# A change to a kernel

A Trainium2 kernel in Tile. Each change is traced through the code before it is run; then its result is given, and at the end why.

## The inputs

From the reference program:

~~~python
D_MODEL = 1024
BATCH = 1
SEQ = 1024
DEPTH = 2
GRID_W = 64
CTX_LEN = 256
N_EVEN = (DEPTH + 1) // 2
N_ODD = DEPTH // 2
D_FF = 4 * D_MODEL
N_MOD = 6
EPS = 1e-6
F32 = jnp.float32
MLA_HEADS = 8
MLA_NOPE = 64
MLA_ROPE = 32
MLA_V = 64
MLA_QK = MLA_NOPE + MLA_ROPE
MLA_Q_RANK = 3 * D_MODEL // 8
MLA_KV_RANK = D_MODEL // 4
ROPE_THETA = 10000.0
Q_BLOCK = 128
GLA_HEADS = 4
GLA_DK = 64
GLA_DV = 128
GLA_GATE_RANK = 16
GLA_GATE_NORM = 16.0
GLA_CHUNK = 64
GDN_HEADS = 8
GDN_DK = 64
GDN_DV = 128
GDN_CONV = 3
GDN_CHUNK = 64
EVEN_SPLITS = (MLA_Q_RANK, MLA_KV_RANK, MLA_ROPE,
               GLA_HEADS * GLA_DK, GLA_HEADS * GLA_DK, GLA_HEADS * GLA_DV, GLA_HEADS * GLA_DV,
               2 * GLA_GATE_RANK)
EVEN_IN = 2240
MIX_WIDTH = MLA_HEADS * MLA_V + GLA_HEADS * GLA_DV
GDN_QKV = 2 * GDN_HEADS * GDN_DK + GDN_HEADS * GDN_DV
ODD_SPLITS = (GDN_QKV, GDN_HEADS * GDN_DV, 2 * GDN_HEADS, 2 * GDN_HEADS)
ODD_IN = 3104
GDN_WIDTH = GDN_HEADS * GDN_DV
def setup_inputs(seed: int = 0) -> dict:
    key = jax.random.key(seed)
    ks = iter(jax.random.split(key, 40))
    nrm = lambda shape, scale: jax.random.normal(next(ks), shape, F32) * scale
    gain = lambda shape: 1.0 + 0.05 * jax.random.normal(next(ks), shape, F32)
    d = D_MODEL
    dt = jnp.exp(jax.random.uniform(next(ks), (N_ODD, 2, GDN_HEADS), F32, np.log(1e-3), np.log(1e-1)))
    return {
        "x": nrm((BATCH, SEQ, d), 1.0),
        "c": nrm((BATCH, d), 1.0),
        "ctx": nrm((BATCH, CTX_LEN, d), 1.0),
        "c_ctx": nrm((d,), 1.0),
        "ada_w": nrm((DEPTH, d, N_MOD * d), 0.5 * d ** -0.5),
        "ada_b": nrm((DEPTH, N_MOD * d), 0.02),
        "norm1_w": gain((DEPTH, d)),
        "norm2_w": gain((DEPTH, d)),
        "mlp_w1": nrm((DEPTH, d, D_FF), d ** -0.5),
        "mlp_w2": nrm((DEPTH, D_FF, d), D_FF ** -0.5),
        "even_w_in": nrm((N_EVEN, d, EVEN_IN), d ** -0.5),
        "mla_q_norm": gain((N_EVEN, MLA_Q_RANK)),
        "mla_w_uq": nrm((N_EVEN, MLA_Q_RANK, MLA_HEADS * MLA_QK), MLA_Q_RANK ** -0.5),
        "mla_kv_norm": gain((N_EVEN, MLA_KV_RANK)),
        "mla_w_ukv": nrm((N_EVEN, MLA_KV_RANK, MLA_HEADS * (MLA_NOPE + MLA_V)), MLA_KV_RANK ** -0.5),
        "gla_gate_up": nrm((N_EVEN, 2, GLA_GATE_RANK, GLA_HEADS * GLA_DK), GLA_GATE_RANK ** -0.5),
        "gla_gate_bias": nrm((N_EVEN, 2, GLA_HEADS * GLA_DK), 0.1),
        "gla_o_norm": gain((N_EVEN, GLA_DV)),
        "even_w_out": nrm((N_EVEN, MIX_WIDTH, d), MIX_WIDTH ** -0.5),
        "gdn_w_in": nrm((N_ODD, d, ODD_IN), d ** -0.5),
        "gdn_conv_w": nrm((N_ODD, GDN_CONV, GDN_QKV), GDN_CONV ** -0.5),
        "gdn_a_log": jnp.log(jax.random.uniform(next(ks), (N_ODD, 2, GDN_HEADS), F32, 1.0, 16.0)),
        "gdn_dt_bias": dt + jnp.log(-jnp.expm1(-dt)),
        "gdn_o_norm": gain((N_ODD, GDN_DV)),
        "gdn_w_out": nrm((N_ODD, GDN_WIDTH, d), GDN_WIDTH ** -0.5),
        "final_norm": gain((d,)),
    }
def setup_inputs(seed=0):
    import zlib
    import numpy as np
    out = dict(_drawn_inputs(seed))
    spreads = {}
    factors = {'ctx': 2.806,
     'c_ctx': 2.895,
     'mla_q_norm': 8.0,
     'mla_w_uq': 3.226,
     'mla_kv_norm': 8.0,
     'gla_gate_bias': 8.0,
     'gla_o_norm': 7.385,
     'gdn_o_norm': 27.253,
     'norm2_w': 3.581}
    for name, (base, spread) in spreads.items():
        noise = np.random.default_rng([zlib.crc32(name.encode()), seed]).standard_normal(out[name].shape)
        drawn = base * np.exp(spread * noise) if base else spread * noise
        out[name] = jnp.asarray(drawn.astype(out[name].dtype))
    for name, factor in factors.items():
        out[name] = (out[name] * factor).astype(out[name].dtype)
    return out
~~~

## The kernel

This version passes the check below. Parts that the changes do not touch are left out, as marked.

~~~python
from contextlib import ExitStack
import numpy as np
import concourse.bass as bass
import concourse.tile as tile
from concourse import mybir
from concourse._compat import with_exitstack
F32 = mybir.dt.float32
F32R = mybir.dt.float32r
I32 = mybir.dt.int32
AF = mybir.ActivationFunctionType
ALU = mybir.AluOpType
AX = mybir.AxisListType
PSUM = bass.MemoryType.PSUM
DRAM = bass.MemoryType.DRAM
D = 1024
KD = D // 128
LAT = 1024
CTX = 256
T = LAT + CTX
NT = T // 128
NTL = LAT // 128
# ... lines 22 to 24 left out
BLOCKS = [(0, 512), (512, 512), (1024, 256)]
# ... lines 26 to 28 left out
def hybrid_backbone(ctx: ExitStack, tc: tile.TileContext, a, out, taps=None):
    nc = tc.nc
    taps = taps or {}
    V, S, G, PE = nc.vector, nc.scalar, nc.gpsimd, nc.tensor
    def pool(stack, name, bufs=1, **kw):
        return stack.enter_context(tc.tile_pool(name=name, bufs=bufs, reuse_waits="tile", **kw))
# ... lines 35 to 48 left out
    def pump(us):
        for it in list(lanes):
            gen, w = it
            t = us * w
            while t > 0:
# ... lines 54 to 58 left out
                if d is None:
# ... lines 60 to 64 left out
    def complete(gen):
        run(gen)
        lanes[:] = [it for it in lanes if it[0] is not gen]
    def run(gen):
        while True:
            try:
                next(gen)
            except StopIteration as e:
                return e.value
    def lane(gen, weight=1.0, front=False):
        lanes.insert(0 if front else len(lanes), (gen, weight))
        return gen
    cc = const.tile([128, KD, 2], F32, name="cc")
    nc.sync.dma_start(out=cc, in_=a["cc"])
    ident = const.tile([128, 128], F32, name="ident")
    nc.sync.dma_start(out=ident, in_=a["ident"])
    ones = const.tile([128, 1], F32, name="ones")
    V.memset(ones, 1.0)
    nw = const.tile([128, 5, KD], F32, name="nw")
# ... lines 84 to 86 left out
    sc = const.tile([128, KD, 2], F32, name="sc")
    S.activation(out=sc, in_=cc, func=AF.Silu)
    S.preload_act_table_set("natural_log_exp_and_others")
    mod = [modp.tile([128, 48, 2], F32, name=f"mod{l}") for l in range(2)]
    A1 = [modp.tile([128, KD, 2], F32, name=f"A1{l}") for l in range(2)]
    A2 = [modp.tile([128, KD, 2], F32, name=f"A2{l}") for l in range(2)]
    def ada_lane(l, mods, cols, wpool, accpool, ppool, ptag, wait=1):
        nj = cols // 128
        for m in mods:
            for u in range(m * D // cols, (m + 1) * D // cols):
                acc = [accpool.tile([128, cols], F32, name=f"acc{c}") for c in range(2)]
                for k in range(KD):
                    w = wpool.tile([128, cols], F32, name="adaw", tag="adaw")
                    nc.sync.dma_start(out=w, in_=a["adaw"][l, k * 128:(k + 1) * 128, u * cols:(u + 1) * cols])
                    for c in range(2):
                        if k == 0:
                            V.tensor_scalar(out=acc[c], in0=w, scalar1=sc[:, k, c:c + 1], scalar2=None, op0=ALU.mult)
                        else:
                            V.scalar_tensor_tensor(out=acc[c], in0=w, scalar=sc[:, k, c:c + 1], in1=acc[c], op0=ALU.mult, op1=ALU.add)
                        yield 0.1 + cols / 960
                for _ in range(wait):
                    yield None
                pt = ppool.tile([128, nj, 2], F32, name="adat", tag=ptag)
                for j in range(nj):
                    for c in range(2):
                        PE.matmul(pt[:, j, c:c + 1], acc[c][:, j * 128:(j + 1) * 128], ones, start=True, stop=True)
                us = slice(u * nj, (u + 1) * nj)
                V.tensor_tensor(out=mod[l][:, us, :], in0=pt, in1=adab[:, l, us].unsqueeze(2).to_broadcast([128, nj, 2]), op=ALU.add)
# ... lines 115 to 132 stand in the diff
            ada_scales(0, 0, slice(4 * half, 4 * half + 4))
    def ada_scales(l, which, ks=slice(0, KD)):
        dst, nrow, m = ((A1[l], l, 1), (A2[l], 2 + l, 4))[which]
        for c in range(2):
            V.scalar_tensor_tensor(out=dst[:, ks, c], in0=mod[l][:, m * 8 + ks.start:m * 8 + ks.stop, c], scalar=1.0, in1=nw[:, nrow, ks],
                                   op0=ALU.add, op1=ALU.mult)
    def split(src, hi, lo, lo_eng, hi_scale=None):
        if hi_scale is None:
            S.copy(out=hi, in_=src)
        else:
            S.activation(out=hi, in_=src, func=AF.Copy, scale=hi_scale)
        lo_eng.tensor_tensor(out=lo, in0=src, in1=hi.bitcast(F32), op=ALU.subtract)
    def load_w(src, wp, n=1024, wbufs=None, eng=None, sp=None):
        st = (sp or wp).tile([128, n], F32, name="wst", tag="wst", **({"bufs": wbufs} if wbufs else {}))
        nc.sync.dma_start(out=st, in_=src)
        hi = wp.tile([128, n], F32R, name="whi", tag="whi")
        lo = wp.tile([128, n], F32R, name="wlo", tag="wlo")
        split(st, hi, lo, eng or G)
        return hi, lo
    def mm3(ps, hi_w, lo_w, hi_x, lo_x, first, last):
        PE.matmul(ps, hi_w, hi_x, start=first, stop=False)
        PE.matmul(ps, hi_w, lo_x, start=False, stop=False)
        PE.matmul(ps, lo_w, hi_x, start=False, stop=last)
    def group(ps, n, nk, w, x, rate, every=1e9):
        t = 0.0
        for k in range(nk):
            mm3(ps[:, :n], *w(k), *x(k), k == 0, k == nk - 1)
# ... lines 160 to 163 left out
    def colk(w, k, m=None):
        return tuple(x[:, k * 128:(k + 1) * 128] for x in w)
# ... lines 166 to 169 left out
        V.tensor_scalar(out=m, in0=ssq, scalar1=-0.5 / (dim * g2), scalar2=-0.5 * EPS / g2, op0=ALU.mult, op1=ALU.add)
        V.tensor_scalar(out=s0, in0=m.bitcast(I32), scalar1=-0.5, scalar2=1597463007.0 - 2.0 ** 22 - 2.0 ** 30, op0=ALU.mult, op1=ALU.add)
        V.tensor_scalar(out=m2, in0=m, scalar1=3.375, scalar2=None, op0=ALU.mult)
        r = s0.bitcast(F32)
        V.tensor_tensor(out=t, in0=r, in1=r, op=ALU.mult)
        V.tensor_tensor(out=t, in0=t, in1=m, op=ALU.mult)
        V.scalar_tensor_tensor(out=t, in0=t, scalar=5.0 / 3.0, in1=t, op0=ALU.add, op1=ALU.mult)
        V.scalar_tensor_tensor(out=y, in0=t, scalar=1.25, in1=r, op0=ALU.add, op1=ALU.mult)
        V.tensor_tensor(out=t, in0=y, in1=y, op=ALU.mult)
        V.tensor_tensor(out=t, in0=t, in1=m2, op=ALU.mult)
        V.scalar_tensor_tensor(out=y, in0=t, scalar=2.25, in1=y, op0=ALU.add, op1=ALU.mult)
        return y
    def rsqrt_pool(p, ssq, n, dim):
        m, t, u, y = (p.tile([128, n], F32, name=x, tag=x) for x in ("rp_m", "rp_t", "rp_u", "rp_y"))
        s0 = p.tile([128, n], I32, name="rp_s", tag="rp_s")
        G.tensor_scalar(out=m, in0=ssq, scalar1=-0.5 / dim, scalar2=-0.5 * EPS, op0=ALU.mult, op1=ALU.add)
        G.tensor_scalar(out=s0, in0=m.bitcast(I32), scalar1=-0.5, scalar2=1597463007.0 - 2.0 ** 22 - 2.0 ** 30, op0=ALU.mult, op1=ALU.add)
        r = s0.bitcast(F32)
        for _ in range(3):
# ... lines 189 to 194 left out
    def stat_lane(hs, c0, n, tp, small, pp, ptag, dim, inc=False, engs=(V, G)):
        acc = []
        for i, h in enumerate(hs):
            sq = tp.tile([128, 512], F32, name="sq", tag="t")
            S.activation(out=sq[:, :n], in_=h[:, c0:c0 + n], func=AF.Square)
            if len(acc) < (1 if inc else 2) or (inc and i == len(hs) - 1):
                acc.append(sq)
            else:
                x = acc[0 if inc else i % 2]
                engs[i % 2].tensor_tensor(out=x[:, :n], in0=x[:, :n], in1=sq[:, :n], op=ALU.add)
            yield 0.4
        for _ in range(2 if inc else 1):
            yield None
        nt = n // 128
        st = pp.tile([128, 512], F32, name="st", tag=ptag)
        last = None
        for t in range(nt):
            for i, x in enumerate(acc):
                last = after(PE.matmul(st[:, t:t + 1], x[:, t * 128:(t + 1) * 128], ones, start=(i == 0), stop=(i == len(acc) - 1)), last)
        r = rsqrt_small(small, st[:, :nt], nt, dim)
        yield 1.2
        return r
    def spread(r, nt, pp, ptag):
        rb = pp.tile([128, 512], F32, name="rb", tag=ptag)
# ... lines 219 to 224 left out
    def norm_lane(hs, c0, n, A, B, dst, tp, small, pp, ptag, r=None, inc=False, rb=None, ks=range(KD)):
# ... lines 226 to 229 left out
        if rb is None:
            rb = spread(r, n // 128, pp, ptag)
# ... lines 232 to 245 left out
    class Act:
# ... lines 247 to 252 left out
        def at(self, k, c0, n):
            b = max(x for x in self.t if x <= c0)
            return tuple(self.t[b][i][k][:, c0 - b:c0 - b + n] for i in (1, 2))
# ... lines 256 to 268 left out
    small_t = keep.tile([128, T], F32, name="small_t")
    cq = [keep.tile([128, T], F32, name=f"cq{i}") for i in range(3)]
    ckv = [keep.tile([128, T], F32, name=f"ckv{i}") for i in range(2)]
# ... lines 272 to 276 left out
    ADAW = 1.3
    gla = {}
    def gla_gates(g):
        for h in range(4):
# ... lines 281 to 285 left out
                ps = g.pp.tile([128, 512], F32, name="ps", tag="p")
# ... lines 287 to 324 left out
            for t0 in (0, 4, 8):
                m = min(4, NT - t0)
                pt = g.pp.tile([128, 4, 128], F32, name="pt", tag="p")
# ... lines 328 to 411 left out
    def gla_tail(g, h, o, ssq):
        r = rsqrt_small(g.sm, ssq, NT, 128)
        V.tensor_tensor(out=o, in0=o, in1=r.unsqueeze(2).to_broadcast([128, NT, 128]), op=ALU.mult)
# ... lines 415 to 418 left out
        for (c0, n) in BLOCKS:
            gs = g.sb.tile([128, 512], F32, name="gs", tag="gtb", bufs=3)
            nc.sync.dma_start(out=gs[:, :n], in_=d_gs[h][:, c0:c0 + n])
            pt = g.pp.tile([128, 512], F32, name="pt", tag="p")
            for i in range(n // 128):
                PE.transpose(pt[:, i * 128:(i + 1) * 128], o[:, c0 // 128 + i, :], ident)
            V.scalar_tensor_tensor(out=gs[:, :n], in0=pt[:, :n], scalar=g.on, in1=gs[:, :n], op0=ALU.mult, op1=ALU.mult)
# ... lines 426 to 430 left out
    def gla_start():
# ... lines 432 to 435 left out
        g.pp = pool(gst, "gpp", 4, space=PSUM, side="right")
# ... lines 437 to 448 left out
        lane(gla_gates(g), 2.0)
        lane(gla_main(g), 2.0)
    with ExitStack() as e1:
        ap_ = pool(e1, "a0")
        a0 = Act()
        a0.add(ap_, "a0", BLOCKS)
        wp = pool(e1, "w0", 2)
        pp = pool(e1, "pp1", 4, space=PSUM)
        def dense0(chunks, blocks, rate=0.6, every=1e9, between=None, ws=None):
            ws = ws or [load_w(a["ewT"][m], wp) for m, _ in chunks]
            for b, (c0, n) in enumerate(blocks):
                for w, (_, dst) in zip(ws, chunks):
                    ps = pp.tile([128, 512], F32, name="ps", tag="p")
                    group(ps, n, KD, lambda k: colk(w, k), lambda k: a0.at(k, c0, n), rate, every)
                    dst(c0, n, ps)
                if between:
                    between(b)
        evp = pool(e1, "evd", 2)
        def to_dram(dst, func=None):
            def f(c0, n, ps):
                t = evp.tile([128, 512], F32, name="evt", tag="evt")
                if func is None:
# ... lines 471 to 475 left out
        def to_sb(dst):
            return lambda c0, n, ps: S.copy(out=dst[:, c0:c0 + n], in_=ps[:, :n])
        with ExitStack() as e2:
            xp = pool(e2, "x0")
            tmp = pool(e2, "tmp0", 5)
            small = pool(e2, "sm0", 2)
            xs = [xp.tile([128, T], F32, name=f"x{k}") for k in range(KD)]
            def load_x(b):
                c0, n = BLOCKS[b]
                for k in range(KD):
                    nc.sync.dma_start(out=xs[k][:, c0:c0 + n], in_=a["xT"][k * 128:(k + 1) * 128, c0:c0 + n])
            def norm0(b, **kw):
                c0, n = BLOCKS[b]
                return norm_lane(xs, c0, n, A1[0], mod[0][:, 0:8, :], lambda k: a0.at(k, c0, n), tmp, small, pp, "p", **kw)
            c0, n = BLOCKS[0]
# ... lines 491 to 523 stand in the diff
            dense0(first, BLOCKS[2:], 0.8, 1.6, None, ws0)
        with ExitStack() as e2:
            aw = pool(e2, "aw1", 5, side="right")
            ac = pool(e2, "ac1", 2, side="right")
            ada = lane(ada_lane(0, (2, 3, 4), 512, aw, ac, pp, "p", 2), ADAW)
            wn = pool(e2, "wn0", 1)
            def dense_N(dst):
                his, los = [], []
                for q in range(4):
                    st = wp.tile([128, 1024], F32, name="wst", tag="wst")
# ... lines 534 to 536 left out
                    split(st, hi.rearrange("p a b -> p (a b)"), lo.rearrange("p a b -> p (a b)"), G)
                    his.append(hi)
                    los.append(lo)
                for t in range(NT):
                    ps = pp.tile([128, 512], F32, name="ps", tag="p")
                    for k in range(KD):
                        hx, lx = a0.at(k, t * 128, 128)
# ... lines 544 to 546 left out
                        PE.matmul(ps, lx, hw, start=False, stop=(k == KD - 1))
                    dst(t, ps)
                    pump(4.5)
            dense0([(2, to_dram(d_gq[1]))], BLOCKS, 0.9)
            dense0([(4, to_dram(d_gk[1]))], BLOCKS, 0.9)
            def gv_out(t, ps):
                v = evp.tile([128, 512], F32, name="evt", tag="evt")
                S.copy(out=v, in_=ps)
                nc.sync.dma_start(out=d_gv[t * 128:(t + 1) * 128, :], in_=v)
            dense_N(gv_out)
            complete(ada)
# ... lines 558 to 561 left out
            st = pp.tile([128, 512], F32, name="ps", tag="p")
# ... lines 563 to 570 left out
        def latent_lane(j, hs, w0, dim):
# ... lines 572 to 575 left out
            for (c0, n) in BLOCKS:
                rb = pp.tile([128, 512], F32, name="ps", tag="p")
                for t in range(n // 128):
                    PE.matmul(rb[:, t * 128:(t + 1) * 128], r[:, c0 // 128 + t:c0 // 128 + t + 1].to_broadcast([128, 128]), ident,
                              start=True, stop=True)
                for i, x in enumerate(hs):
                    xb = x[:, c0:c0 + n]
                    V.scalar_tensor_tensor(out=xb, in0=xb, scalar=mn_w[:, w0 + i:w0 + i + 1], in1=rb[:, :n], op0=ALU.mult, op1=ALU.mult)
                    yield 0.6
        def latent(j, i, hs):
            def f(c0, n, ps):
                S.copy(out=hs[i][:, c0:c0 + n], in_=ps[:, :n])
                sq = evp.tile([128, 512], F32, name="evt", tag="evt")
                S.activation(out=sq[:, :n], in_=ps[:, :n], func=AF.Square)
                lane(lat_stat(j, i, c0, n, sq), front=True)
            dense0([((5, 8)[j] + i, f)], BLOCKS, 0.8, 1.6)
            if i == len(hs) - 1:
                pump(0.1)
                pump(0.1)
                lane(latent_lane(j, hs, (0, 3)[j], (384, 256)[j]))
        for i in range(4):
            dense0([(10 + i, to_dram(d_gs[i], AF.Silu))], BLOCKS, 0.8, 1.6)
            gla["gs", i] = True
            for j, c, hs in (((1, 0, ckv),), ((1, 1, ckv),), ((0, 0, cq), (0, 1, cq), (0, 2, cq)), ())[i]:
                latent(j, c, hs)
    if "gq" in taps:
        for nm, dd in (("gq", d_gq), ("gk", d_gk)):
# ... lines 603 to 614 stand in the diff
            ps = pp.tile([128, 512], F32, name="S", tag=tag)
            for k in range(kt):
                mm3(ps[:, :n], hi[:, k * 128:(k + 1) * 128], lo[:, k * 128:(k + 1) * 128],
                    xh[k][:, c0:c0 + n], xl[k][:, c0:c0 + n], k == 0, k == kt - 1)
            yield c0, n, ps[:, :n]
    with ExitStack() as e2:
        rp = pool(e2, "rope")
        cosT = rp.tile([128, LAT], F32, name="cosT")
        sinT = rp.tile([128, LAT], F32, name="sinT")
        nc.scalar.dma_start(out=cosT, in_=a["cosT"])
# ... lines 625 to 635 stand in the diff
            if c0 < LAT:
                V.tensor_tensor(out=kp, in0=small_t[0:32, cs], in1=cosT[0:32, cs], op=ALU.mult)
                V.tensor_tensor(out=k2, in0=small_t[32:64, cs], in1=sinT[32:64, cs], op=ALU.mult)
                G.tensor_tensor(out=kp, in0=kp, in1=k2, op=ALU.add)
            else:
                G.tensor_copy(out=kp, in_=small_t[0:32, cs])
            kph, kpl = (tmp.tile([32, 512], F32R, name=x, bufs=1)[:, :n] for x in ("kph", "kpl"))
            split(kp, kph, kpl, G)
            G.dma_start(out=d_kp[0][:, cs], in_=kph)
            G.dma_start(out=d_kp[1][:, cs], in_=kpl)
        for t in range(NT):
            ps = pp.tile([128, 512], F32, name="pv", tag="p")
            x0 = slice(t * 128, (t + 1) * 128)
            for k in range(2):
                wvh, wvl = wv[k]
                PE.matmul(ps, ckh[k][:, x0], wvh, start=(k == 0), stop=False)
# ... lines 652 to 658 stand in the diff
            wpe = [load_w(a["uq"][4 + g + 2 * i], wp, 384, eng=V) for i in range(2)]
            for (c0, n, p1), (_, _, p2) in zip(*(proj(0, "uq", 3, cqh, cql, w, pp, "p") for w in wpe)):
                pef = tmp.tile([128, 512], F32, name="pef")
                pes = tmp.tile([128, 512], F32, name="pes")
                peh = tmp.tile([128, 512], F32R, name="peh")
                pel = tmp.tile([128, 512], F32R, name="pel")
                if c0 < LAT:
                    V.tensor_tensor(out=pef[:, :n], in0=p1, in1=cosT[:, c0:c0 + n], op=ALU.mult)
                    V.tensor_tensor(out=pes[:, :n], in0=p2, in1=sinT[:, c0:c0 + n], op=ALU.mult)
                    V.tensor_tensor(out=pef[:, :n], in0=pef[:, :n], in1=pes[:, :n], op=ALU.add)
                else:
                    S.copy(out=pef[:, :n], in_=p1)
                S.activation(out=peh[:, :n], in_=pef[:, :n], func=AF.Copy, scale=MLA_SCALE)
# ... lines 672 to 680 left out
    at = pool(ea, "at", side="right")
    Kh = [at.tile([97, T], F32R, name=f"Kh{i}") for i in range(3)]
    Kl = [at.tile([97, T], F32R, name=f"Kl{i}") for i in range(3)]
    Qh = [[at.tile([97, n], F32R, name=f"Qh{i}_{c0}") for c0, n in BLOCKS] for i in range(3)]
    Ql = [[at.tile([97, n], F32R, name=f"Ql{i}_{c0}") for c0, n in BLOCKS] for i in range(3)]
    Vh = [at.tile([128, NT, 128], F32R, name=f"Vh{i}") for i in range(3)]
    Vl = [at.tile([128, NT, 64], F32R, name=f"Vl{i}") for i in range(3)]
# ... lines 688 to 697 stand in the diff
    act1 = Act()
    act1_stack, elp = ExitStack(), ExitStack()
    mix = Act()
    lp, wm = [None, 2], [None]
    def stage_pools():
        apool = pool(act1_stack, "actA")
        mix.add(apool, "mx", BLOCKS[:1])
        wm[0] = pool(act1_stack, "wm", 3)
        lp[0] = pool(elp, "lo0", 3)
    def prep0(k, b, eng):
        c0, n = BLOCKS[b]
# ... lines 709 to 715 left out
        split(x[:, :n], *mix.at(k, c0, n), eng)
    with ExitStack() as e2:
        vp = pool(e2, "vp", 1, side="right")
        Pp = pool(e2, "Pp", 6, side="right")
        op_ = pool(e2, "op", 2, side="right")
        small = pool(e2, "sma", 4, side="right")
        ppS = pool(e2, "ppS", 5, space=PSUM)
        ppA = pool(e2, "ppA", 2, space=PSUM)
        ppR = pool(e2, "ppR", 1, space=PSUM)
        def pair_ops(m):
            sl = [(2 * m + i) % 3 for i in range(2)]
            wk, wq = load_w(a["ukvk"][m], wp, 256, eng=G if m else V), load_w(a["uq"][m], wp, 384, eng=G if m else V)
# ... lines 728 to 730 left out
            for c0, n, ps in proj(m, "ukvk", 2, ckh, ckl, wk, ppS, "S"):
                for i in range(2):
                    split(ps[64 * i:64 * i + 64, :], Kh[sl[i]][0:64, c0:c0 + n], Kl[sl[i]][0:64, c0:c0 + n], V)
                yield
            for b, (c0, n, ps) in enumerate(proj(m, "uq", 3, cqh, cql, wq, ppS, "S")):
                for i in range(2):
                    g, r0 = (2 * m + i) // 4, 32 * ((2 * m + i) % 4)
                    qh, ql = Qh[sl[i]][b], Ql[sl[i]][b]
                    S.activation(out=qh[0:64, :], in_=ps[64 * i:64 * i + 64, :], func=AF.Copy, scale=MLA_SCALE)
# ... lines 740 to 744 left out
            for i in range(2):
                x = vf[:, :, i * 64:(i + 1) * 64]
                split(x, Vh[sl[i]][:, :, 0:64], Vl[sl[i]], G)
            yield
        def max_ops(hd, b):
            c0, n = BLOCKS[b]
            kb = BLOCKS if b < 2 else BLOCKS[2:]
            qh, kh = Qh[hd % 3][b], Kh[hd % 3]
            mx = small.tile([128, 4, 3], F32, name="mx")
            mr = small.tile([128, 4], F32R, name="mr")
            for qt in range(n // 128):
                for j, (k0, kn_) in enumerate(kb):
                    ps = ppS.tile([128, 512], F32, name="M", tag="S")
                    PE.matmul(ps[:, :kn_], qh[0:96, qt * 128:(qt + 1) * 128], kh[0:96, k0:k0 + kn_], start=True, stop=True)
                    V.tensor_reduce(out=mx[:, qt, j:j + 1], in_=ps[:, :kn_], axis=AX.X, op=ALU.max)
                    yield
            V.tensor_reduce(out=mr[:, :n // 128], in_=mx[:, :n // 128, :len(kb)], axis=AX.X, op=ALU.max)
            yield
            pr = ppR.tile([128, 512], F32, name="pr")
            for qt in range(n // 128):
                PE.matmul(pr[:, qt * 128:(qt + 1) * 128], mr[:, qt:qt + 1].to_broadcast([128, 128]), identr, start=True, stop=True)
# ... lines 766 to 785 left out
        def rcp_ops(m, c0, n):
# ... lines 787 to 790 left out
            for _ in range(3):
                yield
            sq = small.tile([128, 8], F32, name="sq")
# ... lines 794 to 799 left out
        for hd in range(8):
            for b in range(3):
                ks = range(NT) if b < 2 else range(NTL, NT)
                steps += [(hd, b, j, j == NT - 1) for j in ks]
# ... lines 804 to 807 left out
        for _ in jobs:
            next(pj, None)
        jobs = []
        for hd, b, j, last in steps:
# ... lines 812 to 815 left out
            c0, n = BLOCKS[b]
            ps = ppS.tile([128, 512], F32, name="S", tag="S")
            ko = slice(j * 128, (j + 1) * 128)
            mm3(ps[:, :n], Kh[hd % 3][:, ko], Kl[hd % 3][:, ko], Qh[hd % 3][b], Ql[hd % 3][b], True, True)
# ... lines 820 to 823 left out
            if j % 2:
                S.copy(out=ph[:, :n], in_=P_[:, :n])
# ... lines 826 to 830 left out
            if (hd, b, j) == (6, 0, 0):
                el.close()
                stage_pools()
                stage = [4, 5, 6, 7, 0, 1, 2]
            if hd == 6 and b < 2 and j % 2 and stage:
                prep0(stage.pop(0), 0, G)
            if (hd, b, j) == (7, 1, 4):
                wo0 = [load_w(a["ewo"][0], wm[0], wbufs=2)]
# ... lines 839 to 843 left out
            for _ in range(2):
                if jobs and next(jobs[0], 1):
                    jobs.pop(0)
            pend.append((hd, b, j, last, ph, pl))
            if len(pend) > 4:
                pv(pend.pop(0))
        for st in pend:
            pv(st)
        for x in rcps:
            run(x)
    ea.close()
    elp.close()
    hp_stack = ExitStack()
    hp = pool(hp_stack, "hres", side="right")
# ... lines 858 to 869 stand in the diff
            stats = []
            todo = list(prep[i + 1]) if i + 1 < len(passes) else []
            cs = slice(blks[0][0], blks[-1][0] + blks[-1][1])
            for m in range(KD):
                for p0, t0, n in span:
# ... lines 875 to 881 stand in the diff
                    c = 0 if c0 < LAT else 1
                    V.scalar_tensor_tensor(out=h[m][:, c0:c0 + n], in0=ps[:, :n], scalar=mod[l][:, 16 + m, c:c + 1],
                                           in1=h[m][:, c0:c0 + n], op0=ALU.mult, op1=ALU.add)
                    if m == 0:
                        stats.append(stat_only(c0, h, c0, n, tp, rk, pn, "n", D))
                    st = stats[blks.index((c0, n))]
                    next(st)
                    if m == KD - 1:
                        lane(st)
                if m:
                    per = -(-len(todo) // (KD - m))
                    for f in todo[:per]:
                        f()
                    todo = todo[per:]
            for x in stats:
                complete(x)
            if i == 0:
                (c0, n), = blks
# ... lines 900 to 906 stand in the diff
            tp = pool(e1, "tmpr", 4 if then else 12)
            hpool = pool(e1, "hid", 4)
            small = pool(e1, "smm", 1)
            pp = pool(e1, "ppm", 3, space=PSUM)
            rate = 0.35
            def hidden(fs, between=None):
                ws = [load_w(a["w1"][l, f], wp, wbufs=2) for f in fs]
                ths = [(hpool.tile([128, ntok], F32R, name="th", tag="hh"), hpool.tile([128, ntok], F32R, name="tl", tag="hl")) for f in fs]
                for b, (c0, n) in enumerate(blocks):
                    for w, (th, tl) in zip(ws, ths):
                        ps = pp.tile([128, 512], F32, name="ps1", tag="p1")
                        group(ps, n, KD, lambda k: colk(w, k), lambda k: act.at(k, c0, n), 0.8 if between else rate, 1.6)
# ... lines 919 to 921 left out
                        split(r[:, :n], th[:, c0:c0 + n], tl[:, c0:c0 + n], V)
                    if between:
                        between(b)
                hid.extend(ths)
            hid = []
            nls = lanes_in(tp, small, pp, "p1")
            cur = [lane(nls.pop(0))] if nls else []
            def between(b):
                if cur:
                    complete(cur.pop())
# ... lines 932 to 937 stand in the diff
                if not last:
                    for f in range(done + len(hid), done + ng + groups[g + 1]):
                        hidden([f])
                w2 = [load_w(a["w2"][l, done + i], wp, wbufs=2) for i in range(ng)]
                if last and then:
                    then()
                its = [(m, b) for b in tail_blocks for m in range(KD)] if last else [(m, b) for m in range(KD) for b in blocks]
                for m, (c0, n) in its:
                    ps = pp.tile([128, 512], F32, name="ps2", tag="p2", bufs=4)
                    for i in range(ng):
                        th, tl = hid[i]
                        hi, lo = w2[i]
                        mm3(ps[:, :n], hi[:, m * 128:(m + 1) * 128], lo[:, m * 128:(m + 1) * 128],
# ... lines 951 to 954 left out
                    if last:
                        if m == 0:
                            tl_ = tail(tp, small, pp, "p1", c0, n)
                        if tl_:
                            next(tl_)
                            if m == KD - 1:
                                lane(tl_)
                    pump(ng * n / 800 * (0.6 if last else rate))
                del hid[:ng]
                done += ng
            drain()
    apool = pool(act1_stack, "actB")
    mix.add(apool, "mx", BLOCKS[2:])
    act1.add(apool, "m0", BLOCKS[:1])
    with ExitStack() as e1:
# ... lines 970 to 983 stand in the diff
        for k in range(KD):
            nc.sync.dma_start(out=taps["h1"][k], in_=h[k])
    with ExitStack() as e1:
# ... lines 987 to 1000 stand in the diff
    d_h = dram.tile([KD, 128, T], F32, name="d_h")
    d_X = [dram.tile([128, NC, 3, 64], F32, name=f"d_X{m}") for m in range(4)]
    d_v1 = [dram.tile([128, NC, 128], F32, name=f"d_v1{m}") for m in range(4)]
    d_YA = [dram.tile([2, 128, NC, 2, 64], F32, name=f"d_YA{m}") for m in range(4)]
    d_g1 = dram.tile([KD, 128, LAT], F32, name="d_g1")
    for k in range(KD):
        nc.sync.dma_start(out=d_h[k, :, :LAT], in_=h[k][:, :LAT])
    LATE = 3
    sx = ExitStack()
    e0 = ExitStack()
    with ExitStack() as e1:
        pp = pool(e1, "pp1d", 4, space=PSUM)
        def dense1(chunks, blocks, rate=0.75, every=1e9, between=None):
            ws = [w1s.pop() if w1s else load_w(a["owT"][m], wm[0], wbufs=2) for m, _ in chunks]
            for b, (c0, n) in enumerate(blocks):
                for w, (_, dst) in zip(ws, chunks):
                    ps = pp.tile([128, 512], F32, name="ps", tag="p")
                    group(ps, n, KD, lambda k: colk(w, k), lambda k: act1.at(k, c0, n), rate, every)
# ... lines 1019 to 1021 left out
        with ExitStack() as e2:
            kc = pool(e2, "kc")
            small = pool(e2, "smk", 2)
            cv = pool(e2, "cv", 2)
            ptp = pool(e2, "ptp", 4, space=PSUM)
# ... lines 1027 to 1029 left out
            nc.sync.dma_start(out=i2, in_=a["e2"])
# ... lines 1031 to 1037 left out
            def conv_out(m):
                y = cv.tile([128, T], F32, name="y")
                edge = small.tile([128, 1], F32, name="edge")
                def put(c0, n, ps):
                    S.activation(out=y[:, c0:c0 + n], in_=ps[:, :n], func=AF.Copy, scale=cw[:, m, 1:2])
                    if c0 == 0:
                        S.copy(out=edge, in_=ps[:, n - 1:n])
# ... lines 1045 to 1058 left out
            def qk_lane(y, nt, gain, m, key):
                yield None
                nat = cv.tile([128, NT, 128], F32, name="nat", tag="nat")
                ssq = small.tile([128, NT, 2], F32, name="ssq")
                for t0 in range(0, nt, 4):
                    n = min(4, nt - t0)
                    pt = ptp.tile([128, 4, 128], F32, name="pt", tag="t")
                    for i in range(n):
                        PE.transpose(pt[:, i, :], y[:, tok(t0 + i)], ident)
# ... lines 1068 to 1081 left out
                xT = cv.tile([128, T], F32, name="xT", bufs=1)
                for t0 in range(0, nt, 4):
                    n = min(4, nt - t0)
                    pt = ptp.tile([128, 4, 128], F32, name="pt", tag="t")
# ... lines 1086 to 1090 left out
            def v_lane(y, hh):
                yield None
                vn = cv.tile([128, NT, 128], F32, name="vn", tag="nat")
                for t0 in range(0, NT, 4):
                    n = min(4, NT - t0)
                    pt = ptp.tile([128, 4, 128], F32, name="pt", tag="t")
# ... lines 1097 to 1105 left out
            with ExitStack() as e3:
                tmp = pool(e3, "tmp1", 6)
                nl = [lane(norm_of(1, A1, 0, act1, *BLOCKS[1], (tmp, small, ptp, "t"), r=rstat[512]))]
# ... lines 1109 to 1211 left out
            def inv_lane():
                for m in sets:
# ... lines 1214 to 1233 left out
                    X = iv.tile([128, 32, 32], F32, name="X")
# ... lines 1235 to 1265 left out
            def inv_tail(m, Nv, U, Y):
# ... lines 1267 to 1269 left out
                for z in range(2):
                    pq = ptp.tile([128, 16, 32], F32, name="pq", tag="t")
# ... lines 1272 to 1335 left out
        def load_x(n=99):
            while xorder and xfree and n:
                n -= 1
                m, w = xorder.pop(0)
                b = xfree.pop(0)
                cs = slice(4 * w, 4 * w + 4)
                for hp_ in range(2):
                    rr = slice(64 * hp_, 64 * hp_ + 64)
                    for k in ((slice(0, 3),) if w < 4 else (0, 1)):
                        nc.sync.dma_start(out=b[0][rr, :, k, rr], in_=d_X[m][rr, cs, k, :])
                nc.sync.dma_start(out=b[1], in_=d_v1[m][:, cs, :])
                xwin[m, w] = b
# ... lines 1348 to 1372 left out
    mix = Act()
# ... lines 1374 to 1379 left out
    small = pool(op_stack, "sms", 2)
# ... lines 1381 to 1391 left out
    def prep1(m, g, gl, ptp):
# ... lines 1393 to 1397 left out
        pt = ptp.tile([128, 4, 128], F32, name="pt", tag="pt")
# ... lines 1399 to 1412 left out
    with ExitStack() as e1:
# ... lines 1414 to 1419 left out
        xfree.extend(xwindow(1, j, (G, G)) for j in range(2))
# ... lines 1421 to 1423 left out
        def scan_round(items, prev):
# ... lines 1425 to 1432 left out
            pq = [t[:, 0, :] for t in pb]
# ... lines 1434 to 1470 left out
                        V.scalar_tensor_tensor(out=S2, in0=it["S"], scalar=ge[it["s1"]], in1=pS[it["i"]], op0=ALU.mult, op1=ALU.add)
# ... lines 1472 to 1498 left out
        for m0 in (0, 2):
            sts = [[None, None], [None, None]]
# ... lines 1501 to 1551 left out
    def final_lane(tp, small, pp, ptag, c0, n):
        r = yield from stat_lane(h, c0, n, tp, small, pp, ptag, D, True, (G, G))
        rb = spread(r, n // 128, pp, ptag)
# ... lines 1555 to 1571 left out
def prep(inputs):
# ... lines 1573 to 1588 left out
    cq, ckv, kpe, gq, gk, gv, gg, gl = (w[:, o[i]:o[i + 1]] for i in range(8))
    sw = np.arange(32).reshape(2, 2, 8)[:, ::-1, :].reshape(-1)
    small = np.concatenate([kpe, kpe[:, sw], gl, np.zeros((D, 32), f)], 1)
# ... lines 1592 to 1645 left out
~~~

## The check

Each version is built for the chip and then run in the instruction-level simulator with its race detector on. The run must end, and the outputs must be finite and agree with the reference within bounds. A version can fail by a data race, a semaphore race, a deadlock, NaN or inf, wrong values, a read of memory that it has not written, or a refusal by the build. The simulator fills memory that was never written with NaN and refuses most reads of bytes that still belong to an earlier tile. Tile gives a tile its slot at its first write; tiles of one tag take their slots in the order in which the code first writes them, while other ready work may be reordered; a deadlock over slots is found when the kernel is built. The race detector takes semaphore waits and drains, with what follows from them, as order. Queue order serves between TensorE's matmuls and transposes, except in the row-tile case below; on another engine it does not order a compute instruction's write after an earlier compute instruction's read, whatever the distance. It also counts as data races, when nothing orders them, two engines on one PSUM bank and 32-partition quadrant, reads included; two matmuls from different row tiles of one tiling mode into one bank and quadrant; and two Pool instructions in which different Q7 cores both read or both write the same 16 partitions, the cores being counted from each operand's start partition. A wait on an engine's compute instruction covers its earlier compute instructions. Most reads of SBUF or PSUM bytes last written under another tensor's name are refused, padding included.

## Change 1, to the kernel above

~~~diff
--- before.py
+++ after.py
@@ -115,18 +115,27 @@
             for which, src in ((0, 1), (1, 4)):
                 if m == src:
                     ada_scales(l, which)
-    def ada_first(m, half, wpool, ypool, ppool):
+    def ada_load(m, half, ws):
+        u = 2 * m + half
+        for k in range(KD):
+            c = u * 512
+            for w in ws[k]:
+                nc.sync.dma_start(out=w, in_=a["adaw"][0, k * 128:(k + 1) * 128, c:c + w.shape[1]])
+                c += w.shape[1]
+    def ada_first(m, half, ws, sel, ypool, ppool):
         u = 2 * m + half
         py = ppool.tile([128, 512], F32, name="py", tag="q")
         for k in range(KD):
-            w = wpool.tile([128, 512], F32, name="adaw", tag="adaw")
-            nc.sync.dma_start(out=w, in_=a["adaw"][0, k * 128:(k + 1) * 128, u * 512:(u + 1) * 512])
-            PE.matmul(py[:2], sc[:, k, :], w, start=(k == 0), stop=(k == KD - 1))
+            z = 32 * (k % 4)
+            c = 0
+            for w in ws[k]:
+                PE.matmul(py[z:z + 32, c:c + w.shape[1]], sel[1][:, k, :], w, start=(k < 4), stop=(k >= 4 and w is ws[k][-1]), tile_position=(0, z))
+                c += w.shape[1]
         y = ypool.tile([128, 512], F32, name="evt", tag="evt")
-        V.tensor_copy(out=y[:2], in_=py[:2])
+        V.tensor_copy(out=y, in_=py)
         pt = ppool.tile([128, 4, 2], F32, name="adat", tag="q")
         for j in range(4):
-            PE.matmul(pt[:, j, :], y[:2, j * 128:(j + 1) * 128], ident[:2, :2], start=True, stop=True)
+            PE.matmul(pt[:, j, :], y[:, j * 128:(j + 1) * 128], sel[0], start=True, stop=True)
         us = slice(u * 4, u * 4 + 4)
         V.tensor_tensor(out=mod[0][:, us, :], in0=pt, in1=adab[:, 0, us].unsqueeze(2).to_broadcast([128, 4, 2]), op=ALU.add)
         if m == 1:
@@ -491,33 +500,45 @@
             first = [(0, to_sb(small_t)), (1, to_dram(d_gq[0])), (3, to_dram(d_gk[0]))]
             pq = pool(e2, "ppq", 3, space=PSUM)
             e3 = ExitStack()
-            aw = pool(e3, "aw0", 6)
-            ada_first(1, 0, aw, evp, pq)
+            wx = pool(e2, "wx", 1)
+            sx = pool(e3, "sx")
+            sel = (sx.tile([128, 2], F32, name="sel"), sx.tile([128, KD, 32], F32, name="scz"))
+            V.tensor_reduce(out=sel[0], in_=ident.rearrange("p (g c) -> p c g", c=32)[:, 0:2, :], axis=AX.X, op=ALU.add)
+            V.memset(sel[1], 0.0)
+            V.tensor_copy(out=sel[1][:, :, 0:2], in_=sc)
+            late = [[x[:, j * 512:(j + 1) * 512]] for x in cq + ckv + [small_t] for j in range(2)]
+            late += [[xs[k][:, 1024:], xs[k + 1][:, 1024:]] for k in range(0, KD, 2)]
+            late = [late[:8], late[8:]]
             load_x(0)
-            ada_first(0, 0, aw, evp, pq)
+            ada_load(1, 0, late[0])
+            ada_first(1, 0, late[0], sel, evp, pq)
+            ws0 = [load_w(a["ewT"][m], wp) for m in (0, 1)]
+            ada_load(0, 0, late[1])
+            ws0.append(load_w(a["ewT"][3], wx))
             r0 = run(stat_lane(xs, c0, n, tmp, small, pq, "q", D))
             rb = spread(r0, n // 128, pp, "p")
-            ws0 = [load_w(a["ewT"][m], p) for m, p in ((0, wp), (1, wp))]
-            pss = [pp.tile([128, 512], F32, name="ps", tag="p") for _ in range(2)]
+            ada_first(0, 0, late[1], sel, evp, pq)
+            ada_load(1, 1, late[0])
+            ada_load(0, 1, late[1])
+            load_x(1)
+            pss = [pp.tile([128, 512], F32, name="ps", tag="p") for _ in range(3)]
             for half in range(2):
+                ks = range(4 * half, 4 * half + 4)
                 if half:
-                    ada_first(1, 1, aw, evp, pq)
-                    load_x(1)
-                    ada_first(0, 1, aw, evp, pq)
+                    ada_first(1, 1, late[0], sel, evp, pq)
+                    ada_first(0, 1, late[1], sel, evp, pq)
                     load_x(2)
-                    r1 = run(stat_lane(xs, 512, 512, tmp, small, pq, "q", D))
-                run(norm0(0, rb=rb, ks=range(4 * half, 4 * half + 4)))
-                for k in range(4 * half, 4 * half + 4):
-                    for w, ps in zip(ws0, pss):
-                        mm3(ps[:, :n], *colk(w, k), *a0.at(k, c0, n), k == 0, k == KD - 1)
+                run(norm0(0, rb=rb, ks=ks))
+                for ms in ((0, 1), (2,)):
+                    for k in ks:
+                        for m in ms:
+                            mm3(pss[m][:, :n], *colk(ws0[m], k), *a0.at(k, c0, n), k == 0, k == KD - 1)
+                    if half and 0 in ms:
+                        r1 = run(stat_lane(xs, 512, 512, tmp, small, pq, "q", D))
             e3.close()
-            wx = pool(e2, "wx", 1)
-            ws0.append(load_w(a["ewT"][3], wx))
             for (_, dst), ps in zip(first, pss):
                 dst(c0, n, ps)
-            nl = lane(norm0(1, r=r1))
-            dense0(first[2:], BLOCKS[:1], 0.8, 1.6, None, ws0[2:])
-            complete(nl)
+            complete(lane(norm0(1, r=r1)))
             lane(norm0(2))
             dense0(first, BLOCKS[1:2], 0.8, 1.6, None, ws0)
             drain()
@@ -603,12 +624,12 @@
             for i in range(2):
                 nc.sync.dma_start(out=taps[nm][i], in_=dd[i])
     el = ExitStack()
+    wp = pool(el, "wa", 3)
     hip = pool(el, "hip")
+    ckh = [hip.tile([128, T], F32R, name=f"ckh{i}") for i in range(2)]
+    ckl = [hip.tile([128, T], F32R, name=f"ckl{i}") for i in range(2)]
     cqh = [hip.tile([128, T], F32R, name=f"cqh{i}") for i in range(3)]
-    ckh = [hip.tile([128, T], F32R, name=f"ckh{i}") for i in range(2)]
     cql = [hip.tile([128, T], F32R, name=f"cql{i}") for i in range(3)]
-    ckl = [hip.tile([128, T], F32R, name=f"ckl{i}") for i in range(2)]
-    wp = pool(el, "wa", 2)
     def proj(m, nm, kt, xh, xl, w, pp, tag):
         hi, lo = w
         for (c0, n) in BLOCKS:
@@ -625,11 +646,19 @@
         nc.scalar.dma_start(out=sinT, in_=a["sinT"])
         tmp = pool(e2, "tmpq", 2)
         pp = pool(e2, "ppq", 4, space=PSUM)
-        wv = [load_w(a["ukvv"][:, k * 512:(k + 1) * 512], wp, 512) for k in range(2)]
-        for hs, hh, hl in ((ckv, ckh, ckl), (cq, cqh, cql)):
-            for (c0, n) in BLOCKS:
-                for i, x in enumerate(hs):
-                    split(x[:, c0:c0 + n], hh[i][:, c0:c0 + n], hl[i][:, c0:c0 + n], (V, G)[i % 2])
+        sts = []
+        for k in range(2):
+            sts.append(wp.tile([128, 512], F32, name="wst", tag="wst"))
+            nc.sync.dma_start(out=sts[k], in_=a["ukvv"][:, k * 512:(k + 1) * 512])
+        wv = []
+        for (c0, n) in BLOCKS:
+            for i, x in enumerate(ckv):
+                split(x[:, c0:c0 + n], ckh[i][:, c0:c0 + n], ckl[i][:, c0:c0 + n], V if c0 else (V, G)[i % 2])
+            if not c0:
+                for k in range(2):
+                    wv.append(tuple(wp.tile([128, 512], F32R, name=x, tag=x) for x in ("whi", "wlo")))
+                    split(sts[k], *wv[k], (V, G)[k])
+        later = [(cq[i][:, c0:c0 + n], cqh[i][:, c0:c0 + n], cql[i][:, c0:c0 + n], (V, G)[i % 2]) for c0, n in BLOCKS for i in range(3)]
         for (c0, n) in BLOCKS:
             cs = slice(c0, c0 + n)
             kp, k2 = (tmp.tile([32, 512], F32, name=x, bufs=1)[:, :n] for x in ("kp", "k2"))
@@ -652,7 +681,12 @@
                 PE.matmul(ps, ckh[k][:, x0], wvl, start=False, stop=False)
                 PE.matmul(ps, ckl[k][:, x0], wvh, start=False, stop=(k == 1))
             vo = tmp.tile([128, 512], F32, name="vo")
-            S.copy(out=vo, in_=ps)
+            if t % 2:
+                S.copy(out=vo, in_=ps)
+            else:
+                V.tensor_copy(out=vo, in_=ps)
+            if later:
+                split(*later.pop(0))
             nc.sync.dma_start(out=d_v[t * 128:(t + 1) * 128, :], in_=vo)
             pump(1.3)
         for g in range(2):
@@ -688,10 +722,10 @@
     identr = at.tile([128, 128], F32R, name="identr")
     S.copy(out=identr, in_=ident)
     for i in range(3):
-        S.copy(out=Kh[i][96:97, :], in_=ident[96:97, 96:97].to_broadcast([1, T]))
+        G.tensor_copy(out=Kh[i][96:97, :], in_=ident[96:97, 96:97].to_broadcast([1, T]))
         S.activation(out=Kl[i][96:97, :], in_=ident[96:97, 96:97].to_broadcast([1, T]), func=AF.Copy, scale=0.0)
         for q in Ql[i]:
-            S.activation(out=q[96:97, :], in_=ident[96:97, 96:97].to_broadcast([1, q.shape[1]]), func=AF.Copy, scale=0.0)
+            G.tensor_copy(out=q[96:97, :], in_=ident[96:97, 0:1].to_broadcast([1, q.shape[1]]))
         V.tensor_copy(out=Vh[i][:, :, 64:128], in_=ones.unsqueeze(1).to_broadcast([128, NT, 64]))
         G.dma_start(out=Kh[i][64:96, :], in_=d_kp[0])
         G.dma_start(out=Kl[i][64:96, :], in_=d_kp[1])
@@ -858,12 +892,12 @@
     h = [hp.tile([128, T], F32, name=f"h{k}") for k in range(KD)]
     def norm_of(l, A, row, act, c0, n, pools, **kw):
         return norm_lane(h, c0, n, A[l], mod[l][:, row:row + 8, :], lambda k: act.at(k, c0, n), *pools, **kw)
-    def out_proj(l, wname, passes, mix, prep, base, act, add, stack, wp, w, span, sp=None):
+    def out_proj(l, wname, passes, mix, prep, base, act, add, stack, wp, w, span, sp=None, eng=None):
         ws = list(w)
         tp = pool(stack, "to", 5)
         small = pool(stack, "smo", 1)
         pp = pool(stack, "ppo", 3, space=PSUM)
-        pn = pool(stack, "ppn", 2, space=PSUM)
+        pn = pool(stack, "ppn", 3, space=PSUM)
         for f in prep[0]:
             f()
         for i, blks in enumerate(passes):
@@ -875,7 +909,7 @@
                     if cs.start <= p0 < cs.stop:
                         nc.scalar.dma_start(out=h[m][:, p0:p0 + n], in_=base(m)[:, t0:t0 + n])
             for m in range(KD):
-                w = ws.pop(0) if ws else load_w(a[wname][m], wp, wbufs=2, sp=sp)
+                w = ws.pop(0) if ws else load_w(a[wname][m], wp, wbufs=2, sp=sp, eng=eng)
                 for (c0, n) in blks:
                     ps = pp.tile([128, 512], F32, name="ps", tag="p")
                     group(ps, n, KD, lambda k: colk(w, k), lambda k: mix.at(k, c0, n), 0.6, 1.6)
@@ -900,7 +934,7 @@
                 add()
                 nl = lane(norm_of(l, A2, 24, act, c0, n, (tp, small, pn, "n"), r=rstat[c0]))
         complete(nl)
-    def mlp(l, blocks, tail_blocks, act, lanes_in, tail, wp, then=None):
+    def mlp(l, blocks, tail_blocks, act, lanes_in, tail, wp, then=None, begun=None):
         groups = [2] * 16 if then else [2] * 14 + [1, 3]
         ntok = blocks[-1][0] + blocks[-1][1]
         with ExitStack() as e1:
@@ -932,6 +966,8 @@
                 if nls:
                     cur.append(lane(nls.pop(0)))
             hidden(range(3), between)
+            if begun:
+                begun()
             done = 0
             for g, ng in enumerate(groups):
                 last = g == len(groups) - 1
@@ -970,14 +1006,9 @@
         mp = pool(e1, "mixT")
         mix.add(mp, "mx", BLOCKS[1:2])
         lp[:] = pool(e1, "lo", 2), 1
-        aw = pool(e1, "aw5", 2)
-        ac = pool(e1, "ac5", 1)
-        pa_ = pool(e1, "ppa5", 1, space=PSUM)
-        ada = lane(ada_lane(0, (5,), 256, aw, ac, pa_, "a", 4), 0.5)
         out_proj(0, "ewo", [BLOCKS[:1], BLOCKS[1:]], mix,
                  [[], [lambda k=k, b=b: prep0(k, b, G if k % 2 else V) for b in (1, 2) for k in range(KD)]],
-                 lambda m: a["xT"][m * 128:(m + 1) * 128, :], act1, lambda: None, e1, wm[0], wo0, [(0, 0, 512), (512, 512, T - 512)])
-        complete(ada)
+                 lambda m: a["xT"][m * 128:(m + 1) * 128, :], act1, lambda: None, e1, wm[0], wo0, [(0, 0, 512), (512, 512, T - 512)], eng=V)
     act1.t[512] = mix.t[0]
     act1.t[LAT] = mix.t[LAT]
     if "h1" in taps:
@@ -987,14 +1018,17 @@
         aw = pool(e1, "aw2", 2)
         ac = pool(e1, "ac2", 1)
         pa_ = pool(e1, "ppa2", 1, space=PSUM)
-        lane(ada_lane(1, range(6), 256, aw, ac, pa_, "a", 4), 0.6)
+        ada5 = lane(ada_lane(0, (5,), 256, aw, ac, pa_, "a", 4), 0.8)
         def tail0(tp, small, pp, tag, c0, n):
             if c0 == 0:
                 return norm_of(1, A1, 0, act1, c0, n, (tp, small, pp, tag), inc=True)
             return stat_only(c0, h, c0, n, tp, rk, pp, tag, D) if c0 < LAT else None
+        def ada1():
+            complete(ada5)
+            lane(ada_lane(1, range(6), 256, aw, ac, pa_, "a", 4), 0.6)
         w1s = []
         mlp(0, BLOCKS, BLOCKS, act1, lambda *p: [norm_of(0, A2, 24, act1, c0, n, p, r=rstat[c0]) for c0, n in BLOCKS[1:]], tail0,
-            wm[0], lambda: w1s.append(load_w(a["owT"][0], wm[0], wbufs=2)))
+            wm[0], lambda: w1s.append(load_w(a["owT"][0], wm[0], wbufs=2)), ada1)
     if "h2" in taps:
         for k in range(KD):
             nc.sync.dma_start(out=taps["h2"][k], in_=h[k])
~~~

### Trace

1. The diff, hunk by hunk.
- `ada_load` DMAs adaLN weights into given slices. `ada_first` spreads k over four 32-partition column tiles of `py` (tag "q") and folds them with `sel`.
- Block-0 prologue: pool `aw0` goes, `wx` moves up, `sx` holds `sel`/`scz`; weights land in `cq`, `ckv`, `small_t` and `xs[:, 1024:]`; three `pss`.
- `wa` goes from 2 to 3 bufs and opens before `hip`; the tile order there changes.
- `wv` is loaded by hand; the cq splits become `later`, popped in the V loop; `vo` is evacuated by S or V.
- Row 96 of `Kh` and `Ql` is now written by G.
- `out_proj`: `ppn` 3, `eng`. `mlp`: `begun`. The m=5 ada lane moves from out_proj into the MLP.

2. `late`. `cq + ckv + [small_t]` is 6 tiles × 2 halves = 12 one-piece entries of 512 columns, then 4 pairs of 256. `late[0]` is entries 0–7. `late[1]` is four one-piece entries (k=0..3) and four pairs (k=4..7). Each sums to 512 columns, matching `u * 512`.

3. Does a second start wipe a partial sum? The Trainium skill's PSUM page says `first_mm` clears the bits of the whole bank × written quadrants. `start=(k < 4)`: k=0..3 go to z=0,32,64,96, one 512-wide matmul each, so one start per quadrant, and the 32-column stationary fills it exactly. k=4..7 return to the same z without start and accumulate; the pairs touch columns 0:256 and 256:512, both with bits set. No pair has k<4. For pairs `stop` falls on the second piece only; the same page says `last_mm` has no effect.

4. Is all of `py` written before `V.tensor_copy(out=y, in_=py)`? Four quadrants × 512 columns: yes. `scz` is memset to 0 and columns 0:2 copied from `sc`, so rows z+2..z+31 are zero. `sel[0]` reduces `ident` over g: 1 where p%32==c. `y[:, j..].T @ sel[0]` then gives the sum over quadrants of row 32g+c, the [128,2] wanted. Values hold. Column tiles of one row tile may share a bank in disjoint partitions, and start partition z equals the tile column, as the TensorE page asks.

5. Buffer reuse of the borrowed slices. `ada_load(1, 1, late[0])` follows `ada_first(1, 0, ...)` in code; `ada_load(0, 1, late[1])` follows `ada_first(0, 0, ...)`. `load_x(2)`, which overwrites `xs[:, 1024:]`, follows `ada_first(0, 1, ...)`. `load_x(0)` and `load_x(1)` touch only columns 0:1024. The first real write of `small_t` is `dst(c0, n, ps)`, after both halves; cq and ckv come later, after this stack. All use the same tile names, so Tile tracks the hazards. The sync queue meets no cycle: each waiting DMA needs only earlier matmuls.

6. Slots. Tag "p", 4 bufs: `rb` (spread) plus three `pss` = 4. In the halves only tag "q" is otherwise allocated, `rb` being passed in. `norm0(1, r=r1)` allocates its `rb` after `norm0(0)` has finished reading the old one. Tag "q", 3 bufs: py, adat, st, py, adat, ... each short-lived. Banks 4+3=7. `wp` holds m=0,1 in two slots, `wx` holds m=3. No deadlock shows.

7. Space in the prologue: printed tiles give keep 30720, a0 81920, w0 24576, evd 4096, x0 40960, tmp0 10240, wx 12288, sx about 1056 = 205856 bytes, against about 212,800. Remaining about 7,000 must hold const, mod, A1, A2 and sm0, visibly about 3 KB. Growth over the old peak is about 1 KB, since the 12 KB of `aw` is replaced by the 12 KB of `wx`. Some tiles are left out; the printed ones fit.

8. Order of modulation. Half 0 needs A1 and mod for ks 0..3: from `ada_first(1,0)` and `ada_first(0,0)`, both earlier. Half 1 runs `(1,1)` and `(0,1)` before `norm0`. `r1` is computed after `load_x(1)`. Pool closing order is LIFO: e3 closes above `wx`.

9. The `wa` part. `sts` are DMA'd before the split; `wv` is made in block 0, before the V loop. `later` has 9 entries and the loop 10 trips, so it empties before the `cqh` reads in `proj(0, "uq", ...)`. `V.tensor_copy(out=vo, in_=ps)` reads PSUM, legal for V. The third buffer only eases slots; the total in attention cannot be formed from printed lines.

10. Row 96 on G. `ident[96:97, 96:97]` is 1 and `ident[96:97, 0:1]` is 0, so values match the old ones. Both operands are in SBUF, and G already writes F32R in `split`. Could core numbering race? Counted from start partition 96, core 0 touches partitions 96..111, which core 6 serves in a start-0 Pool operation. Writes of the same bytes by an earlier Pool tile in that address range would be a tile reuse, for which Tile emits releases. No printed Pool instruction writes these rows again (`Kl` row 96 stays on S), and no other printed one reads `ident`. If the detector needs no byte overlap, neighbouring 128-partition splits on G would matter; no printed wait settles that. It remains the open risk.

11. `out_proj`: banks ppo 3 + ppn 3 = 6, with `ppa5` gone, as 3+2+1 before. The layer-1 call is left out; it grows from 5 to 6 there, and what else holds banks is unseen.

12. The m=5 move. `out_proj` uses `mod[..., 16 + m]` (m=2) and A2/row 24 (3, 4), not 5. In `mlp`, `begun()` runs after `hidden(range(3), between)` and does `complete(ada5)` before any w2 trip, so rows 40..47 exist. Should `ada5` be exhausted already, `run` returns at once. `ada1` then reuses aw, ac and pa_ sequentially. Tail0 reads only mods 0 and 1 of layer 1, the first 8 of 24 units (about 47 us of lane work), while 15 groups pump first; `drain()` finishes the rest. Banks 3+4+1=8, unchanged.

13. Weighing: the column-tiled accumulation, the likeliest trap, closes on `start=(k < 4)` with single pieces there. The riskiest new access is the G copy at partition 96, closed for bytes by Tile's tracking, with the literal core rule left open; next come the unseen layer-1 banks. No certain fault was found, so the forecast is a pass.

Verdict before the run: it passes the check (chance of passing: 73 in 100).

### Result

The version passed the check. It also gave the right result on a Trainium2 chip.

## Why change 1 passed

A near version produced NaN or inf:

~~~text
NonfiniteError: dt.float32@gab_1695_set:[[1280, 128], [1, 1280]]_acted has 17418 nonfinite elements, 10.631103515625%
~~~

From that version to this one:

~~~diff
--- before.py
+++ after.py
@@ -522,5 +522,4 @@
             ada_load(0, 1, late[1])
             load_x(1)
-            load_x(2)
             pss = [pp.tile([128, 512], F32, name="ps", tag="p") for _ in range(3)]
             for half in range(2):
@@ -529,4 +528,5 @@
                     ada_first(1, 1, late[0], sel, evp, pq)
                     ada_first(0, 1, late[1], sel, evp, pq)
+                    load_x(2)
                 run(norm0(0, rb=rb, ks=ks))
                 for ms in ((0, 1), (2,)):
~~~

The easiest place to break is the borrowed memory. `late += [[xs[k][:, 1024:], xs[k + 1][:, 1024:]] for k in range(0, KD, 2)]` makes the context columns of `xs` hold the adaLN weights for k=4..7 of `late[1]`, and `load_x(2)` writes those same columns (`BLOCKS[2]` is `(1024, 256)`). The passing version keeps `load_x(2)` after `ada_first(0, 1, late[1], sel, evp, pq)`, the last read.

The near version calls `load_x(2)` right after `load_x(1)`, so it comes after `ada_load(0, 1, late[1])` and before that read. Tile keeps the code's order of accesses to a tile; it orders the two writes and the read correctly, and the matmuls duly take x in place of weights. No race is reported. By the code, rows 4..7 of `mod[0]` (m=0) then take their k=4..7 terms from the context input (`ctx`, drawn at scale 1.0 and multiplied by 2.806), where `ada_w` has scale `0.5 * d ** -0.5`, about 0.016.

The message shows 17418 of 163840 elements (10.63%) non-finite in an activated `gab` tile. Likely the oversized shift reaches the GLA gates and overflows an activation there; those lines are left out and the chain was not run step by step. The deciding rule, the last write before a read wins, comes from the code.

The trace in hindsight. Step 5 decided it: "`load_x(2)`, which overwrites `xs[:, 1024:]`, follows `ada_first(0, 1, ...)`", exactly the line that the near version moves. The counts hold when redone: 12 + 4 entries in step 2, 205856 bytes and about 7,000 left in step 7, 9 entries against 10 trips in step 9, 8 of 24 units and about 47 us in step 12. The pass settles for the checker the Pool copies at partition 96 (step 10) and the bank count of the layer-1 `out_proj` call (step 11); the chip also gave the right result. Step 7 rested partly on left-out tiles, and step 11 on a left-out call.

To carry over. When a change parks weights in slices of tiles that a later load fills, find the last read of each slice and check that the load's call stands after it in the code: Tile orders accesses as written, so a load placed too early replaces the weights with no race reported.
